# A change to a kernel

A Trainium2 kernel in raw Bass. Each change is traced through the code before it is run; then its result is given, and at the end why.

## The inputs

From the reference program:

~~~python
D_MODEL = 1024
BATCH = 1
SEQ = 256
DEPTH = 2
D_MIX = D_MODEL
D_FF = 2816
NSA_HEADS = 8
NSA_KV_GROUPS = 2
NSA_HEAD_DIM = 64
NSA_GROUP_SIZE = NSA_HEADS // NSA_KV_GROUPS
NSA_OUT = NSA_HEADS * NSA_HEAD_DIM
NSA_KV_DIM = NSA_KV_GROUPS * NSA_HEAD_DIM
CMP_BLOCK = 32
CMP_STRIDE = 16
SLC_BLOCK = 64
SLC_TOPK = 8
WINDOW = 512
Q_BLOCK = 128
POOL_WINDOWS = (2, 4, 8, 16)
POOL_GROUPS = 4
POOL_GROUP_DIM = 64
POOL_DIM = POOL_GROUPS * POOL_GROUP_DIM
GLA_HEADS = 4
GLA_KEY_DIM = 32
GLA_VAL_DIM = 64
GLA_GATE_RANK = 16
GLA_TAU = 16.0
GLA_CHUNK = 64
GLA_QK = GLA_HEADS * GLA_KEY_DIM
GLA_OUT = GLA_HEADS * GLA_VAL_DIM
IN_SPLITS = (NSA_OUT, NSA_KV_DIM, NSA_KV_DIM, NSA_KV_DIM, NSA_KV_DIM, NSA_KV_DIM, NSA_KV_DIM,
             3 * NSA_HEADS, POOL_DIM, GLA_QK, GLA_QK, GLA_OUT, GLA_GATE_RANK, GLA_OUT)
D_IN = NSA_OUT + 6 * NSA_KV_DIM + 3 * NSA_HEADS + POOL_DIM + 2 * GLA_QK + 2 * GLA_OUT + GLA_GATE_RANK
ALPHA = (2.0 * DEPTH) ** 0.25
LN_EPS = 1e-5
def setup_inputs(seed=0):
    out = dict(first_inputs(seed))
    for name, value in second_inputs(seed + 1).items():
        if name != "x":
            out[name + "_2"] = value
    return out
def setup_inputs(seed=0):
    import zlib
    import numpy as np
    out = dict(_drawn_inputs(seed))
    spreads = {}
    factors = {'cmp_pe': 3.684,
     'gla_ba': 3.363,
     'gla_norm_g': 3.501,
     'ada_b_2': 2.834,
     'ln_mix_b_2': 3.331,
     'ln_ffn_g_2': 8.388,
     'ln_ffn_b_2': 9.415,
     'mlstm_conv_b_2': 4.379,
     'mlstm_norm_w_2': 35.122,
     'mlstm_skip_2': 42.294,
     's5_lambda_re_2': 64.0,
     's5_lambda_im_2': 54.36,
     's5_b_re_2': 47.824,
     's5_b_im_2': 63.448,
     's5_c_re_2': 63.232,
     's5_c_im_2': 49.792,
     's5_log_dt_2': 40.752,
     's5_b_glu_2': 23.86,
     'ln_mix_g_2': 3.007}
    for name, (base, spread) in spreads.items():
        noise = np.random.default_rng([zlib.crc32(name.encode()), seed]).standard_normal(out[name].shape)
        drawn = base * np.exp(spread * noise) if base else spread * noise
        out[name] = __import__('jax').numpy.asarray(drawn.astype(out[name].dtype))
    for name, factor in factors.items():
        out[name] = (out[name] * factor).astype(out[name].dtype)
    return out
~~~

## The kernel

This version passes the check below. Parts that the changes do not touch are left out, as marked.

~~~python
from contextlib import ExitStack
import numpy as np
import concourse.bass as bass
from concourse import mybir
F32 = mybir.dt.float32
F32R = mybir.dt.float32r
U32 = mybir.dt.uint32
ALU = mybir.AluOpType
ACT = mybir.ActivationFunctionType
AX_X = mybir.AxisListType.X
P = 128
SEQ = 256
NT = SEQ // P
D = 1024
KD = D // P
DEPTH = 2
D_FF = 2816
CHUNK = 512
# ... lines 19 to 47 left out
SLOT = KD * CHUNK
# ... lines 49 to 81 left out
    at, cols, start = {}, [], 0
    for name, a in parts.items():
        a = np.asarray(a, np.float32)
        at[name] = (start, a.shape[1])
# ... lines 86 to 99 left out
        self.at = {n: i + 1 for i, n in enumerate(self.names)}
        assert len(self.at) == len(self.names)
        self.made = 0
    def inc(self, name, rep=0):
        assert self.at[name] + rep * len(self.names) == self.made + 1, (name, self.names[self.made % len(self.names)])
        self.made += 1
        return self.sem, 1
    def after(self, name, rep=0):
        return self.sem, rep * len(self.names) + self.at[name]
class Panel:
    def __init__(self, slot, landed, over, before):
        self.slot, self.landed, self.over, self.before = slot, landed, over, before
# ... lines 112 to 115 left out
    def take(self, slot=None, dmas=1, over=None):
        if slot is None:
            slot = self.next
            self.next = (slot + 1) % SLOTS
        self.landed[slot][0] += 16 * dmas
        if over is None:
            self.uses[slot] += 1
            over = self.freed[slot], self.uses[slot]
        before, self.over[slot] = self.over[slot], [over, over]
        return Panel(slot, self.landed[slot][0], over, [b for i, b in enumerate(before) if b is not None and b not in before[:i]])
    def take_place(self, place, over):
        slot, at = divmod(place, 2)
        self.landed[slot][at] += 16
        before, self.over[slot][at] = self.over[slot][at], over
# ... lines 130 to 132 left out
        self.place, self.landed, self.before = place, landed, before
# ... lines 134 to 142 left out
HALF = SLOT // 2
# ... lines 144 to 150 left out
def program(nc, A, out, const_at, stages, ctx):
    def sb(name, shape, dt=F32):
        return ctx.enter_context(nc.sbuf_tensor(name, shape, dt))
    def sem(name):
        return ctx.enter_context(nc.semaphore(name))
    psum = ctx.enter_context(nc.psum_tensor("psum", [P, 8, 512], F32))
    n_const = sum(n for _, n in const_at.values())
    consts = sb("consts", [P, n_const])
    def const(name):
        start, n = const_at[name]
        return consts[:, start:start + n]
    ident, ones = const("ident"), const("ones")
# ... lines 163 to 193 left out
    places = (("ring", [P, SLOTS, SLOT]), ("tail", [P, HALF]), ("xT", [P, KD, SEQ]), ("z", [P, NT, D]), ("arena", [P, ARENA]))
    with ExitStack() as named:
        ring, tail, xT, z, arena = (named.enter_context(nc.sbuf_tensor(n, shape, F32)) for n, shape in places)
    ring_r, tail_r, xT_r, z_r, arena_r = (sb(n + "_r", shape, F32R) for n, shape in places)
    class Carve:
        def __init__(self, start=0, end=ARENA, of=None):
            self.at, self.end, self.of = start, end, arena if of is None else of
        def take(self, *dims, parts=P):
            n = int(np.prod(dims))
            v = self.of[0:parts, self.at:self.at + n]
            self.at += n
            assert self.at <= self.end, (self.at, self.end)
            if len(dims) == 1:
                return v
            names = "abcd"[:len(dims)]
            return v.rearrange(f"p ({' '.join(names)}) -> p {' '.join(names)}", **dict(zip(names[1:], dims[1:])))
    cv = Carve()
# ... lines 211 to 286 left out
    mlV = Events(sem("ml_dve"), ["xl0", "lo0", "xl1", "xl2", "lo1"] +
# ... lines 288 to 291 left out
                  "hs00", "hs01", "hs02", "hs03", "yl00", "yl01", "mv1", "hn1", "hs10", "hs11", "yl02", "yl03",
                  "hs12", "hs13", "yl10", "yl11", "wl20", "wl21", "wl30", "wl31", "yl12", "yl13"])
    mlG = Events(sem("ml_pool"), ["zeros"] + [f"y{i}" for i in turned])
    S5_UNITS = 2 * KD
    def s5_pe_order():
        names = []
        for n in range(S5_UNITS + 1):
# ... lines 299 to 304 stand in the diff
                names.append(f"kb{k - 1}")
            if odd:
                names.append(f"ct{k}")
            elif k >= 2:
                names.append(f"y{k - 2}")
        return names + [f"y{KD - 1}"]
    def s5_act_order():
        names = ["bt4", "bt5"]
        for k in range(KD):
            if k + 1 < KD:
                names.append(f"phase{k + 1}")
            names.append(f"ct{k}")
            if k >= 1:
                names.append(f"kc{k - 1}")
            names.append(f"cr{k}")
            names += [f"abs{k + 1}", f"rot{k + 1}"] if k + 1 < KD else ["gelu0", "xh0"]
            if k == 0:
                names += ["bt6", "bt7"]
        return names + [f"kc{KD - 1}"]
    def s5_dve_order():
# ... lines 325 to 337 stand in the diff
                 ["ones", "bias", "up0", "up1", "up2", "gelu1", "xh1", "up3", "sig00", "sig01"] +
                 [f"up{i}" for i in range(4, 8)] + ["sig10", "sig11"])
    s5V = Events(sem("s5_dve"), ["lam_dt", "turn", "b_wide", "b_next", "angle0"] + s5_dve_order())
    s5G = Events(sem("s5_pool"), ["ct_clear"] + [n for k in range(KD) for n in (f"x{2 * k}", f"x{2 * k + 1}", f"c{k}")])
    rg = Ring(ring_freed)
    PN = {}
    def plan_ffn(key):
# ... lines 345 to 350 left out
    for st in stages:
# ... lines 352 to 373 left out
        elif st == "s5":
            for name in "sx":
                PN["s5", "scratch_" + name] = rg.take(dmas=0, over=s5P.after("y7") if name == "x" else s5G.after(f"x{S5_UNITS - 1}"))
            for i in range(4):
                PN["s5", "glu", i] = rg.take(i, over=s5P.after(("gate01", "val01", "gate11", "val11")[i]))
# ... lines 379 to 391 left out
        slot, at = divmod(pn.place, 2)
        n = pn.landed if e is None else e * STRIDE["landed"][slot][at] + pn.landed
        return (ring_landed, half_landed)[at][slot], n
    def place(pn, of=None):
        slot, at = divmod(pn.place, 2)
        return (ring if of is None else of)[:, slot, at * HALF:(at + 1) * HALF]
# ... lines 398 to 416 left out
    def start_sp(sp):
        sp.dma_start(ident, A["consts"][:, 0:P]).then_inc(consts_landed, 16)
# ... lines 419 to 463 left out
    def columns_act(act):
        act.wait_ge(param_cols, 4)
        act.copy(cols_a[:, :], psum[:, 0, 0:120]).then_inc(param_ready, 1)
        act.copy(cols_b[:, :], psum[:, 1, 0:110]).then_inc(param_ready, 1)
        act.copy(lam[:, :], psum[:, 2, 0:96]).then_inc(param_ready, 1)
        act.copy(pe_col[:, :, :], psum[:, 3, 0:4 * CMP_BLOCK].rearrange("p (v j) -> p v j", v=4)).then_inc(param_ready, 1)
# ... lines 470 to 480 left out
    def columns_dve(dve):
        dve.wait_ge(params_landed, NPARAM[0])
        dve.tensor_copy(lam_nat[64:96, :].rearrange("s (g p) -> s g p", g=2),
                        dt_nat[64:96, :].unsqueeze(2).to_broadcast([32, 2, S5_P])).then_inc(param_rows, 1)
    def start_pe(pe):
        pe.wait_ge(consts_landed, 16)
        for _ in range(8):
            pe.matmul(psum[:, 4, 0:P], ident, ident, start=True, stop=True)
# ... lines 489 to 491 left out
    def columns_pe(pe):
        pe.wait_ge(params_landed, NPARAM[0])
        pe.wait_ge(param_rows, 2)
        pe.transpose(psum[:, 0, 0:120], cols_a_nat[0:120, :], ident[0:120, 0:120]).then_inc(param_cols, 1)
        pe.transpose(psum[:, 1, 0:110], cols_b_nat[0:110, :], ident[0:110, 0:110]).then_inc(param_cols, 1)
        pe.transpose(psum[:, 2, 0:96], lam_nat[:, :], ident[0:96, 0:96]).then_inc(param_cols, 1)
        for v in range(4):
            last = pe.transpose(psum[:, 3, v * CMP_BLOCK:(v + 1) * CMP_BLOCK],
                                pe_nat[:, v, :, :].rearrange("j a d -> j (a d)"), ident[0:CMP_BLOCK, 0:CMP_BLOCK])
# ... lines 501 to 514 left out
    def copy_xT_act(act, q, t):
        for b in range(2):
# ... lines 517 to 520 left out
            act.copy(dst, psum[:, i, :].rearrange("p (k n) -> p k n", k=4)).then_inc(xT_ready, 1)
# ... lines 522 to 539 left out
    def split_xT_dve(dve, q, t):
        for b in range(2):
# ... lines 542 to 544 left out
            dve.tensor_tensor(xT_r[:, part[0], part[1]], psum[:, i, :].rearrange("p (k n) -> p k n", k=4),
                              xh[:, t, part[0], :], ALU.subtract).then_inc(xl_ready, 1)
# ... lines 547 to 549 left out
    def split_u_dve(dve, n, t):
        part = slice(t * P, (t + 1) * P)
        dve.wait_ge(xh_ready, NT * n + t + 1)
        dve.tensor_tensor(xT_r[:, :, part], xT[:, :, part], xh[:, t, :, :], ALU.subtract).then_inc(xl_ready, 2)
# ... lines 554 to 702 left out
        def __init__(self, key, tiles=NT, e=None):
# ... lines 704 to 723 left out
        def before(self, g, lag=2):
# ... lines 725 to 747 left out
    def ffn_pe(pe, r):
        key, e, tiles = r.key, r.e, r.tiles
# ... lines 750 to 758 left out
        def half_up(i):
            kind, c, j = half_of(i)
            low = place(PN[key, i], ring_r)
# ... lines 762 to 766 left out
            low = low.rearrange("p (k n) -> p k n", n=w)
# ... lines 768 to 839 left out
        def last_halves():
            q = [q for q in FFN_OF if FFN_OF[q] == r.n][0]
            last = range(FFN_HALVES - UPPERS, FFN_HALVES)
            for t in range(tiles):
                for i in last:
# ... lines 845 to 848 left out
                    low = place(PN[key, i], ring_r).rearrange("p (f n) -> p f n", n=D)
# ... lines 850 to 871 left out
        def half_down(i):
            f0 = half_of(i)[1]
            last_half = i == FFN_HALVES - 1
            low = place(PN[key, i], ring_r)
# ... lines 876 to 880 left out
            low = low.rearrange("p (f n) -> p f n", n=D)
# ... lines 882 to 909 left out
        def mod(c):
# ... lines 911 to 915 left out
            if v in (2, 5):
                row = 4 * l + 2 * (v // 3) + part
                pe.matmul(dst[0:1, :], ones[:, 0:1], ada_acc[:, :], start=True, stop=False)
                pe.matmul(dst[0:1, :], ident[0:8, row:row + 1], ada_gb[:, :], start=False, stop=True).then_inc(mod_done, 1)
# ... lines 920 to 971 left out
        before = PN[r.key, "upper"][i // 2].before if r.e is None and i < UPPERS else []
# ... lines 973 to 978 left out
    def lower_dve(dve, r, i):
        raw, low = place(PN[r.key, i]), place(PN[r.key, i], ring_r)
        dve.wait_ge(upper_ready, r.halves + (i + 1))
        dve.tensor_tensor(low, raw, upper[i % UPPERS], ALU.subtract).then_inc(lower_ready, 1)
# ... lines 983 to 989 left out
        tiles = r.tiles
# ... lines 991 to 1040 left out
    def ffn_dve(dve, step, r):
        tiles = r.tiles
# ... lines 1043 to 1054 left out
        def lower_h(c):
            nf = CHUNKS[c][1] // P
            for t in range(tiles):
                part = slice(4 * c, 4 * c + nf), slice(t * P, (t + 1) * P)
                dve.wait_ge(hT_ready, r.first + (tiles * c + t + 1))
                dve.tensor_tensor(r.hTl[:, part[0], part[1]],
                                  r.banks(c, t)[0][:, 0:nf * P].rearrange("p (f n) -> p f n", f=nf),
                                  r.hT[:, part[0], part[1]], ALU.subtract).then_inc(hL_ready, 1)
        has_mod = r.n is not None and r.n < 4
        for i in range(FFN_HALVES):
# ... lines 1065 to 1090 left out
                    ada(dve, step, r.n, UP_END[i], 0)
                    ada(dve, step, r.n, UP_END[i], 1)
            if r.n == 3 and "s5" in stages and i == UP_HALVES + 4:
                s5_turns_dve(dve, step)
            if r.n == 3 and "s5" in stages and i == UP_HALVES + 6:
                s5_discrete_dve(dve, step)
# ... lines 1097 to 1102 stand in the diff
            if r.last and i == 6:
                named_dve(dve, step)
            if r.last and UP_HALVES + 2 <= i < UP_HALVES + 8:
                summed_dve(dve, i - UP_HALVES - 2)
            if i in (UP_HALVES + 2, UP_HALVES + 3) and tiles == 1 and not r.last:
                gathered_dve(dve, r.e + 1, (i - UP_HALVES - 2,))
            if i in (UP_HALVES + 5, UP_HALVES + 6) and tiles == 1 and not r.last:
                gathered_lower_dve(dve, r.e + 1, (i - UP_HALVES - 5,))
    def ada(dve, step, n, c, j):
# ... lines 1112 to 1117 left out
        sums = ada_acc[:, j * (CHUNK // 2):(j + 1) * (CHUNK // 2)]
        for k in range(KD):
            src = ada_w[:, j, k, :]
            if k == 0:
                ins = dve.tensor_scalar(sums, src, cond[:, k:k + 1], None, ALU.mult)
            else:
                ins = dve.scalar_tensor_tensor(sums, src, cond[:, k:k + 1], sums, ALU.mult, ALU.add)
# ... lines 1125 to 1129 left out
    def mod_out(dve, n, c, sums):
# ... lines 1131 to 1134 left out
        if v in (2, 5):
# ... lines 1136 to 1138 left out
            dve.tensor_scalar(gate_row[0:1, j % 2, :], sums[0:1, :], 1.0, None, ALU.add).then_inc(mod_ready, 1)
        else:
            bias = cols_b[:, l * 48 + a * 4:l * 48 + a * 4 + 4]
            dve.scalar_tensor_tensor(mod_col[:, l, v, part * 4:part * 4 + 4], sums[:, 0:4],
# ... lines 1143 to 1164 left out
    cv = Carve()
# ... lines 1166 to 1199 left out
    cv = Carve(cv.at, of=arena_r)
# ... lines 1201 to 1203 left out
    out_upper = [arena_r[:, out_at + j * HALF:out_at + (j + 1) * HALF].rearrange("p (k n) -> p k n", n=CHUNK) for j in range(3)] + \
                [tail_r[:, :].rearrange("p (k n) -> p k n", n=CHUNK)]
    def out_half(l, j, of=None):
        slot = (ring if of is None else of)[:, PN["mix", l, "out", j // 2].slot, (j % 2) * HALF:(j % 2 + 1) * HALF]
# ... lines 1208 to 1218 left out
    def out_low_dve(dve, l, j):
        dve.wait_ge(*outH.after(f"w{j}", l))
        dve.tensor_tensor(out_half(l, j, ring_r), out_half(l, j), out_upper[j], ALU.subtract).then_inc(*outL.inc(f"w{j}", l))
    def bank(i):
        return psum[:, i, :]
# ... lines 1224 to 1250 left out
    def mix_acc(t):
        first = 0 if t == 0 else 6
        return psum[:, first:first + 2, :].rearrange("p b n -> p (b n)")
    def mix_pe(pe, l, q):
# ... lines 1255 to 1269 left out
        def scores(i):
# ... lines 1271 to 1277 left out
            for j in range(nr):
                for g in range(GROUPS):
                    rows_ = group_rows(g)
# ... lines 1281 to 1308 left out
        def mixed(t, i, ks):
# ... lines 1310 to 1313 left out
            for k in ks:
                high, low = out_upper[2 * i + k // 4][:, k % 4, :], out_half(l, 2 * i + k // 4, ring_r)[:, k % 4, :]
# ... lines 1316 to 1430 left out
        for pair in range(2):
# ... lines 1432 to 1434 left out
            for i in (2 * pair, 2 * pair + 1):
                dst = half(0, pair)[group_rows(i % 2), :]
                mm = pe.matmul(dst[:, P:SEQ], u_sb[:, 1, i * HD:(i + 1) * HD], bands[:, i, SEQ:SEQ + P], start=False, stop=True,
                               skip_group_check=True)
# ... lines 1439 to 1560 left out
    def mix_dve(dve, step, l):
# ... lines 1562 to 1573 left out
        dve.tensor_tensor_scan(gl_b, const("gla_go"), gl_min, 0.0, ALU.mult, ALU.add).then_inc(*mixV.inc("gl_b", l))
# ... lines 1575 to 1594 left out
        for n, (of, first) in enumerate(((5, SEQ), (4, 0), (5, 0))):
# ... lines 1596 to 1664 left out
        dve.tensor_tensor(vblk[:, :, :, :].rearrange("p r g d -> p g r d"),
# ... lines 1666 to 1668 left out
                          .to_broadcast([P, GROUPS, REP, HD]), ALU.mult).then_inc(*mixV.inc("vblk", l))
# ... lines 1670 to 1712 left out
        def low_o(t):
            dve.wait_ge(*mixA.after(f"oT{t}", l))
            dve.tensor_tensor(xT_r[:, 0:REP, t * P:(t + 1) * P], bank(1 + 2 * t).rearrange("p (r n) -> p r n", r=REP),
                              xh[:, t, 0:REP, :], ALU.subtract).then_inc(*mixedL.inc(f"oT{t}", l))
# ... lines 1717 to 1757 left out
    def out_raw(i, j, of=None):
# ... lines 1759 to 1781 left out
    def out_lower_dve(dve, i, j):
        dve.wait_ge(*mlA.after(f"wh{i}{j}"))
        dve.tensor_tensor(out_raw(i, j, ring_r), out_raw(i, j), out_high(i, j), ALU.subtract).then_inc(*mlV.inc(f"wl{i}{j}"))
# ... lines 1785 to 1829 left out
    def ml_half(j, of=None):
# ... lines 1831 to 1841 left out
    def ml_lower_dve(dve, j):
        dve.wait_ge(*mlA.after(f"up{j}"))
        dve.tensor_tensor(ml_half(j, ring_r), ml_half(j), ml_upper[j % 2], ALU.subtract).then_inc(*mlV.inc(f"lo{j}"))
# ... lines 1845 to 1853 left out
    def ml_split_dve(dve, i):
        k, n = ml_part(i)
        dve.wait_ge(*mlA.after(f"xh{i}"))
        dve.tensor_tensor(xT_r[:, k, n], xT[:, k, n], ml_xh[:, k, n], ALU.subtract).then_inc(*mlV.inc(f"xl{i}"))
    def mlstm_pe(pe):
# ... lines 1859 to 1874 left out
        def first_products():
            dst, low = fill_bank("in0"), ml_half(0, ring_r)
# ... lines 1877 to 1894 left out
        for j in range(1, 2 * NP2):
            dst = fill_bank(f"in{j}")
            pe.wait_ge(*mlV.after(f"lo{j}"))
            low = ml_half(j, ring_r)
# ... lines 1899 to 1909 left out
        for which, src in enumerate((xc, xm)[::-1]):
            for ct in range(ML_T):
# ... lines 1912 to 1915 left out
                rows_ = slice(32 * (ct % 4), 32 * (ct % 4 + 1))
# ... lines 1917 to 2098 left out
    def mlstm_dve(dve, step):
# ... lines 2100 to 2103 left out
        def build_bd(buf, w, name):
            dve.tensor_tensor(block_diag(buf),
                              w.unsqueeze(2).to_broadcast([P, ML_T, P // QKV_BLOCK, QKV_BLOCK]),
                              const("blk4").unsqueeze(1).unsqueeze(3).to_broadcast([P, ML_T, P // QKV_BLOCK, QKV_BLOCK]),
                              ALU.mult).then_inc(*mlV.inc(name))
        for j in range(NP2):
# ... lines 2110 to 2124 left out
            if j == 6:
                for o in range(QKV_BLOCK):
                    ins = dve.tensor_scalar(ml_spread[:, o, :].rearrange("p (n i) -> p n i", i=QKV_BLOCK),
                                            const("blk4").unsqueeze(2).to_broadcast([P, P // QKV_BLOCK, QKV_BLOCK]),
                                            const("lane4")[:, o:o + 1], None, ALU.mult)
# ... lines 2130 to 2134 left out
        for o in range(QKV_BLOCK):
            by_o = qkv_w[:, :, :, o].rearrange("p i t -> p (i t)").unsqueeze(2).to_broadcast([P, 3 * ML_T, 2 * ML_HEADS])
# ... lines 2137 to 2164 left out
        dve.tensor_tensor(gts[:, :, :], bank(7)[:, 0:2 * 2 * ML_HEADS].rearrange("p (t g) -> p t g", t=NT),
                          gate_b[:, :].unsqueeze(1).to_broadcast([P, NT, 2 * ML_HEADS]), ALU.add).then_inc(*mlV.inc("gts"))
# ... lines 2167 to 2170 left out
        dve.scalar_tensor_tensor(logf[:, :, :], gts[:, :, ML_HEADS:], 0.0, logf[:, :, :], ALU.min, ALU.subtract)\
# ... lines 2172 to 2175 left out
        link(dve.tensor_tensor(ml_a[:, :, :], gts[:, :, 0:ML_HEADS], f_ps, ALU.subtract))
        for b in PN["ml", "scratch_s"].before:
            dve.wait_ge(*b)
        for t in range(NT):
            ins = dve.tensor_tensor(diag[:, t, :, :], ident.unsqueeze(1).to_broadcast([P, ML_HEADS, P]),
                                    ml_a[:, t, :].unsqueeze(2).to_broadcast([P, ML_HEADS, P]), ALU.mult)
# ... lines 2182 to 2185 left out
        causal = const("causal")[:, P:2 * P].unsqueeze(1).to_broadcast([P, ML_HEADS, P])
# ... lines 2187 to 2216 left out
        def normalized(t, ins):
# ... lines 2218 to 2223 left out
            for hh in range(ML_HEADS):
                ins = dve.tensor_scalar(hn[:, t, hh * ML_HD:(hh + 1) * ML_HD], bank(VALUE_BANKS[t * ML_HEADS + hh]),
                                        ml_mv[:, t, hh, 0:1], ml_rs[:, t, hh:hh + 1], ALU.subtract, ALU.mult)
# ... lines 2227 to 2264 left out
                own = slice(4 * i, 4 * i + 4), slice(t * P, (t + 1) * P)
                pool.tensor_tensor(xc[:, own[0], own[1]], xc[:, own[0], own[1]], sz[:, own[0], own[1]], ALU.mult)\
                    .then_inc(*mlG.inc(f"y{t}{i}"))
    QUAD = 4
    TURN = 6.2831850
    PAIRS = SEQ // 2
# ... lines 2271 to 2276 stand in the diff
    c_part = cv.take(2, QUAD, 2 * S5_H)
    assert cv.at <= 3 * HALF
    sig = Carve(2 * HALF).take(2 * NT, CHUNK)
    cv = Carve(3 * HALF)
    BT = cv.take(2, 2, KD, P)
    CT = cv.take(2, 3, QUAD, 2 * S5_H)
    h_parts_end = 2 * FT * SEQ
    assert cv.at <= h_parts_end
    cv = Carve(h_parts_end)
    rot_even = cv.take(2, QUAD, PAIRS)
    phase = cv.take(QUAD, PAIRS)
    CT_next = cv.take(2, 3, QUAD, 2 * S5_H)
    glu_ones = Carve(cv.at, of=arena_r).take(P, parts=1)
    assert cv.at + P <= y_end - HALF
    glu_hi = [of.rearrange("p (k n) -> p k n", n=CHUNK) for of in
              (tail_r[:, :], arena_r[:, 3 * HALF:4 * HALF], arena_r[:, 4 * HALF:5 * HALF], arena_r[:, 0:HALF])]
    bias_hi, bias_low = arena_r[0:1, y_end:y_end + HALF], arena_r[0:1, y_end - HALF:y_end]
    y_row = y_sum[:, :, :].rearrange("p t d -> p (t d)")
    b_wide, b_next = (row.rearrange("p (a s g h) -> p a s g h", a=2, s=S5_T, g=2) for row in (y_row, arena[:, y_end:y_end + HALF]))
    z_row = z[:, :, :].rearrange("p t d -> p (t d)")
    b_nat = z_row[:, 0:1024].rearrange("p (a s h) -> p a s h", a=2, s=S5_T)
    whole_first, whole = (psum[:, b, :].rearrange("p (j n) -> p j n", n=PAIRS) for b in (3, 4))
    steps = const("steps").rearrange("p (m i) -> p i m", i=2)[:, 0, :]
    b_t1, b_t2 = [z_row[:, 1024 + 512 * i:1536 + 512 * i].rearrange("p (s h) -> p s h", s=S5_T) for i in range(2)]
    cv = Carve(ada_w_end)
    lam_dt, turn, l_mag, l_sin, l_cos, l_abs, l_kr, l_ki, l_den, l_t1, l_t2, l_mag2, l_lr, l_kr2, l_ki2 = (
        cv.take(S5_T) for _ in range(15))
# ... lines 2304 to 2311 left out
    def s5_discrete_act(act):
        act.wait_ge(*s5V.after("lam_dt"))
        act.activation(l_mag, lam_dt, ACT.Exp).then_inc(*s5A.inc("mag"))
        act.wait_ge(*s5V.after("turn"))
# ... lines 2316 to 2319 left out
        act.activation(l_mag2, lam_dt, ACT.Exp, scale=2.0).then_inc(*s5A.inc("mag2"))
    def s5_turns_dve(dve, step):
# ... lines 2322 to 2325 left out
        dve.tensor_tensor(lam_dt, l_re, l_abs, ALU.mult).then_inc(*s5V.inc("lam_dt"))
        link(dve.scalar_tensor_tensor(l_t1, l_im, 1.0 / (2.0 * np.pi), l_abs, ALU.mult, ALU.mult))
        link(dve.tensor_scalar(l_t2, l_t1, ROUND, ROUND, ALU.add, ALU.subtract))
        dve.tensor_tensor(turn, l_t1, l_t2, ALU.subtract).then_inc(*s5V.inc("turn"))
# ... lines 2330 to 2333 left out
    def s5_discrete_dve(dve, step):
# ... lines 2335 to 2339 left out
        link(dve.tensor_scalar(l_cos, l_lr, 1.0, None, ALU.subtract))
        link(dve.tensor_tensor(l_sin, l_sin, l_mag, ALU.mult))
        for out_, p_, q_, op in ((l_kr, l_re, l_im, ALU.add), (l_ki, l_im, l_re, ALU.subtract)):
# ... lines 2343 to 2346 left out
            else:
                link(dve.tensor_tensor(out_, l_t2, l_t1, ALU.subtract))
            link(dve.tensor_tensor(out_, out_, l_den, ALU.mult))
        for out_, other, op in ((l_kr2, l_ki, ALU.subtract), (l_ki2, l_kr, ALU.add)):
# ... lines 2351 to 2353 left out
    def s5_scale_b_dve(dve, step, piece):
# ... lines 2355 to 2360 left out
        kr, ki = (v.unsqueeze(2).to_broadcast([P, S5_T, S5_H]) for v in ((l_kr, l_ki), (l_kr2, l_ki2))[later])
        own = const("b_own").unsqueeze(1).unsqueeze(3).to_broadcast([P, S5_T, 2, S5_H])
        dve.tensor_tensor(b_t1, kr, b_nat[:, part, :, :], ALU.mult)
        link(dve.tensor_tensor(b_t2, ki, b_nat[:, 1 - part, :, :], ALU.mult))
        link(dve.tensor_tensor(b_t1, b_t1, b_t2, ALU.add if part else ALU.subtract))
        ins = dve.tensor_tensor(wide[:, part, :, :, :], b_t1.unsqueeze(2).to_broadcast([P, S5_T, 2, S5_H]), own, ALU.mult)
        if part == 0:
            link(ins)
        else:
            ins.then_inc(*s5V.inc(("b_wide", "b_next")[later]))
            dve.wait_ge(*s5V.after(("b_wide", "b_next")[later]))
    def s5_states():
        s, xs = (slot_of(PN["s5", name]) for name in ("scratch_s", "scratch_x"))
        return (s.rearrange("p (i a j n) -> p i a j n", i=8, a=2, j=2),
                xs.rearrange("p (i a j n) -> p i a j n", i=2, a=4, j=QUAD))
    def s5_unit(n):
        k, u = divmod(n, 2)
        return k, (rot_even, rot_odd)[k % 2][:, :, 2 * u:2 * u + 2, :], slice(2 * u, 2 * u + 2)
# ... lines 2379 to 2385 stand in the diff
        sp.wait_ge(halves_used, 5 * FFN_HALVES)
        for i, part in enumerate(("re", "im")):
            src = A[f"s5_c_{part}_2"][0].rearrange("(t g) h p -> (g h) t p", g=KD)
            for copy in range(2):
                sp.dma_start(c_nat[:, i, :, copy * S5_P:(copy + 1) * S5_P], src).then_inc(c_landed, 16)
        sp.wait_ge(x_ready, NT * 8)
# ... lines 2392 to 2398 left out
    def s5_pool(pool, step):
        scanned, prods = s5_states()
        pool.wait_ge(halves_used, 5 * FFN_HALVES)
        pool.memset(CT[:, :, :, :, :], 0.0).then_inc(*s5G.inc("ct_clear"))
        for b in PN["s5", "scratch_x"].before:
            pool.wait_ge(*b)
        for n in range(S5_UNITS):
            k, r, j = s5_unit(n)
            pool.wait_ge(*s5V.after(f"scan{n}"))
            if k >= 2 and n % 2 == 0:
                pool.wait_ge(*s5P.after(f"y{k - 2}"))
            pool.tensor_tensor(prods[:, k % 2, 0:2, j, :], scanned[:, n % 8], both(r[:, 0]), ALU.mult)
            pool.tensor_tensor(prods[:, k % 2, 2:4, j, :], scanned[:, n % 8], both(r[:, 1]), ALU.mult).then_inc(*s5G.inc(f"x{n}"))
# ... lines 2412 to 2415 left out
            if k >= 1:
                pool.wait_ge(*s5G.after(f"c{k - 1}"))
# ... lines 2418 to 2420 left out
            pool.tensor_tensor(after[:, 1:3], after[:, 1:3], c_part, ALU.subtract).then_inc(*s5G.inc(f"c{k}"))
    def s5_angles(act, k):
        if k > 0:
            act.wait_ge(*s5A.after(f"rot{k - 1}"))
        for j in range(QUAD):
            turns = turn[:, QUAD * k + j:QUAD * k + j + 1]
# ... lines 2427 to 2429 left out
    def s5_angle_dve(dve, k):
        dve.wait_ge(*s5A.after(f"phase{k}"))
        dve.scalar_tensor_tensor(phase, whole if k > 0 else whole_first, ROUND, phase, ALU.subtract, ALU.subtract)\
           .then_inc(*s5V.inc(f"angle{k}"))
    def s5_rotations(act, k):
        r = (rot_even, rot_odd)[k % 2]
        act.wait_ge(*s5V.after(f"angle{k}"))
        if k >= 2:
            act.wait_ge(*s5V.after(f"w{2 * k - 3}"))
            act.wait_ge(*s5G.after(f"x{2 * k - 3}"))
# ... lines 2440 to 2443 left out
    def s5_copy_b(act, i):
        act.wait_ge(*s5P.after(f"bt{i}"))
        half, which = divmod(i, 4)
        act.copy(BT[:, which // 2, which % 2, 4 * half:4 * half + 4, :], bank(turned_b(i)).rearrange("p (k n) -> p k n", n=P))\
           .then_inc(*s5A.inc(f"bt{i}"))
    def s5_act(act, step):
        def place_c(k):
            act.wait_ge(*s5P.after(f"ct{k}"))
            if k == 0:
                act.wait_ge(*s5G.after("ct_clear"))
            if k >= 2:
                act.wait_ge(*s5P.after(f"y{k - 2}"))
            for g in range(2):
                own = slice(g * S5_P, (g + 1) * S5_P)
                for v, (part, sign) in enumerate(((0, 1.0), (1, -1.0), (0, -1.0))):
                    src = bank(7)[own, part * P:(part + 1) * P].rearrange("p (j g h) -> p j g h", j=QUAD, g=2)
                    ins = act.mul(CT[own, k % 2, v, :, g * S5_H:(g + 1) * S5_H], src[:, :, g, :], sign)
            ins.then_inc(*s5A.inc(f"ct{k}"))
        def scaled_c(k):
            act.wait_ge(*s5A.after(f"ct{k}"))
            for j in range(QUAD):
                ins = act.mul(CT_next[:, k % 2, :, j, :], CT[:, k % 2, :, j, :], l_lr[:, QUAD * k + j:QUAD * k + j + 1])
            ins.then_inc(*s5A.inc(f"cr{k}"))
        def copy_kernel(k):
            act.wait_ge(*s5P.after(f"kb{k}"))
# ... lines 2469 to 2493 left out
        glu_upper_act(act, 3, s5G.after(f"x{S5_UNITS - 1}"))
        gate_sig(act, 0, 0)
        gate_sig(act, 0, 1)
        glu_upper_act(act, 4, s5P.after("gate01"))
        glu_upper_act(act, 5, None)
        glu_upper_act(act, 6, s5P.after("val01"))
        glu_upper_act(act, 7, None)
        gate_sig(act, 1, 0)
    def gelu(act, half):
        k1 = KD // 2 * (half + 1)
        act.wait_ge(*s5V.after(f"y{k1 - 1}"))
# ... lines 2505 to 2508 left out
    def glu_place(i, of):
        pn = PN["s5", "glu", i // 2]
        return of[:, pn.slot, (i % 2) * HALF:(i % 2 + 1) * HALF].rearrange("p (k n) -> p k n", n=CHUNK)
# ... lines 2512 to 2518 left out
    def glu_lower_dve(dve, i):
        dve.wait_ge(*s5A.after(f"up{i}"))
        dve.tensor_tensor(glu_place(i, ring_r), glu_place(i, ring), glu_high(i), ALU.subtract).then_inc(*s5V.inc(f"low{i}"))
    def gate_sig(act, h_, t):
        act.wait_ge(*s5P.after(f"gate{h_}{t}"))
        act.wait_ge(*s5G.after(f"c{KD - 1}"))
        act.activation(sig[:, 2 * h_ + t, :], glu_sum(2 * h_, t), ACT.Sigmoid).then_inc(*s5A.inc(f"sig{h_}{t}"))
    def s5_dve(dve, step):
        scanned, _ = s5_states()
        def skip_u(k):
            dve.wait_ge(*s5P.after(f"y{k}"))
            steps_of = xT[:, k, :].rearrange("p (m i) -> p m i", i=2)
            dve.scalar_tensor_tensor(steps_of, steps_of, col_a("s5_d", k),
# ... lines 2532 to 2567 stand in the diff
            dve.tensor_tensor(xT_r[:, part, :], xT[:, part, :], glu_xh[:, part, :], ALU.subtract).then_inc(*s5V.inc(f"xl{half}"))
        low_x(0)
        skip_u(KD - 2)
        glu_lower_dve(dve, 0)
        skip_u(KD - 1)
        low_x(1)
        glu_lower_dve(dve, 1)
        dve.wait_ge(*s5A.after("bias"))
        dve.tensor_tensor(bias_low, z_row[0:1, :], bias_hi, ALU.subtract).then_inc(*s5V.inc("bias_low"))
# ... lines 2577 to 2583 left out
    def gated_dve(dve, step, h_, t):
# ... lines 2585 to 2591 left out
        dve.wait_ge(*s5P.after(f"val{h_}{t}"))
# ... lines 2593 to 2595 left out
    def s5_turn_b_pe(pe):
        pe.wait_ge(*s5V.after("angle0"))
# ... lines 2598 to 2606 left out
    def turn_b(pe, i):
        half, which = divmod(i, 4)
        for k in range(4):
            s0 = QUAD * (4 * half + k)
            mm = pe.transpose(bank(turned_b(i))[:, k * P:(k + 1) * P],
                              (b_wide, b_next)[which // 2][:, which % 2, s0:s0 + QUAD, :, :].rearrange("p s g h -> p (s g h)"),
                              ident)
        mm.then_inc(*s5P.inc(f"bt{i}"))
# ... lines 2615 to 2617 left out
    def s5_pe(pe):
        _, prods = s5_states()
        x_at = xT[:, :, :].rearrange("p k (m i) -> p k i m", i=2)
        def channels(j):
            return slice(32 * j, 32 * j + 32)
        def outputs(k):
            pe.wait_ge(*s5G.after(f"x{2 * k + 1}"))
            if k < 2:
                pe.wait_ge(*s5A.after("bt7"))
            else:
                pe.wait_ge(*s5V.after(f"y{k - 2}"))
            even, odd = (bank(6 - k % 2)[:, i * PAIRS:(i + 1) * PAIRS] for i in range(2))
            for i, v in enumerate((0, 1, 1, 2)):
                for j in range(QUAD):
                    pe.matmul(even[channels(j), :], CT[:, k % 2, v, j, :], prods[:, k % 2, i, j, :], start=i == 0, stop=i == 3)
            pe.wait_ge(*s5A.after(f"kc{k}"))
            pe.matmul(odd, kernel_0[:, k % 2, :], x_at[:, k, 1, :], start=True, stop=True)
            pe.wait_ge(*s5G.after(f"c{k}"))
            for i, v in enumerate((0, 1, 1, 2)):
                for j in range(QUAD):
                    mm = pe.matmul(odd[channels(j), :], CT_next[:, k % 2, v, j, :], prods[:, k % 2, i, j, :],
                                   start=False, stop=True, skip_group_check=True)
            mm.then_inc(*s5P.inc(f"y{k}"))
        def turn_c(k):
            if k == 0:
                pe.wait_ge(c_landed, 16 * 4)
                pe.wait_ge(*s5V.after("k_zero"))
            elif k == 1:
                pe.wait_ge(*s5A.after("ct0"))
            for i in range(2):
                mm = pe.transpose(bank(7)[:, i * P:(i + 1) * P], c_nat[:, i, k, :], ident)
            mm.then_inc(*s5P.inc(f"ct{k}"))
        def same_step(k):
            pe.wait_ge(*s5A.after(f"ct{k}"))
            if k >= 1:
                pe.wait_ge(*s5A.after(f"kc{k - 1}"))
            for part in range(2):
                for j in range(QUAD):
                    mm = pe.matmul(bank(7)[channels(j), SEQ + 32 * j:SEQ + 32 * j + 32],
                                   b_wide[:, part, QUAD * k + j, :, :].rearrange("p g h -> p (g h)"), CT[:, k % 2, part, j, :],
                                   start=part == 0, stop=part == 1)
            mm.then_inc(*s5P.inc(f"kb{k}"))
# ... lines 2660 to 2682 stand in the diff
                        pe.wait_ge(*s5A.after(f"bt{i - 2}"))
                    turn_b(pe, i)
            if (odd or n == S5_UNITS) and k >= 1:
                same_step(k - 1)
            if odd:
                turn_c(k)
            elif k >= 2:
                outputs(k - 2)
        def value(p, t, half, x_low, w_low, first=False):
            of = xT_r if x_low else glu_xh
            w = glu_place(2 * p + half, ring_r) if w_low else glu_high(2 * p + half)
            for k in range(KD // 2):
                pe.matmul(glu_sum(p, t), of[:, KD // 2 * half + k, t * P:(t + 1) * P], w[:, k, :],
                          start=first and k == 0, stop=False)
        def biased(p, t):
            h_, is_value = divmod(p, 2)
            c0 = (1 - is_value) * D + h_ * CHUNK
            pe.wait_ge(*s5V.after("bias_low"))
            pe.matmul(glu_sum(p, t), glu_ones, bias_hi[:, c0:c0 + CHUNK], start=False, stop=False)
            pe.matmul(glu_sum(p, t), glu_ones, bias_low[:, c0:c0 + CHUNK], start=False, stop=True)\
              .then_inc(*s5P.inc(f"{('gate', 'val')[is_value]}{h_}{t}"))
        pe.wait_ge(*s5V.after("scan14"))
# ... lines 2705 to 2708 left out
        pe.wait_ge(*s5V.after("xl0"))
# ... lines 2710 to 2712 left out
        pe.wait_ge(*s5V.after("low0"))
# ... lines 2714 to 2718 left out
        pe.wait_ge(*s5V.after("xl1"))
        for t in range(NT):
            value(0, t, 1, True, False)
        pe.wait_ge(*s5V.after("low1"))
# ... lines 2723 to 2725 left out
        for p, tiles in ((1, (0, 1)), (2, (0,)), (3, (0,)), (2, (1,)), (3, (1,))):
            for t in tiles:
# ... lines 2728 to 2731 left out
                for half in range(2):
                    pe.wait_ge(*s5V.after(f"low{2 * p + half}"))
# ... lines 2734 to 2741 left out
    def route_pe(pe, q):
# ... lines 2743 to 2754 left out
        pe.matmul(bank(6)[:, 0:EXPERTS], const("upto"), r_sel[:, 0, :], start=True, stop=True)
        pe.matmul(bank(6)[:, EXPERTS:2 * EXPERTS], ones, r_sel[:, 0, :], start=True, stop=False)
        pe.matmul(bank(6)[:, EXPERTS:2 * EXPERTS], const("upto"), r_sel[:, 1, :], start=False, stop=True)
# ... lines 2758 to 2764 left out
    def route_dve(dve, step):
# ... lines 2766 to 2768 left out
        def largest(values, v, one):
            link(dve.tensor_reduce(v, values, AX_X, ALU.max))
            link(dve.tensor_tensor(r_eq, values, v.to_broadcast(wide), ALU.is_ge))
            link(dve.scalar_tensor_tensor(r_eq, numbers, -float(EXPERTS), r_eq, ALU.add, ALU.mult))
            link(dve.tensor_reduce(r_at, r_eq, AX_X, ALU.min))
            link(dve.scalar_tensor_tensor(one, numbers, -float(EXPERTS), r_at.to_broadcast(wide), ALU.add, ALU.is_equal))
        numbers = const("experts").unsqueeze(1).to_broadcast(wide)
# ... lines 2776 to 2785 left out
        dve.tensor_tensor(r_e, r_v2, r_v1, ALU.subtract).then_inc(routed, 1)
# ... lines 2787 to 2792 left out
        link(dve.tensor_scalar(r_rank[:, :, 0:EXPERTS], r_cum, 1.0, None, ALU.subtract))
# ... lines 2794 to 2800 left out
        dve.tensor_tensor(r_g1, r_one, r_w1.to_broadcast(wide), ALU.mult)
        link(dve.tensor_tensor(r_g2, r_two, r_w2.to_broadcast(wide), ALU.mult))
        dve.tensor_tensor(expert_gate[:, :, :], r_g1, r_g2, ALU.add).then_inc(moe_added, 1)
        dve.wait_ge(moe_added, 1)
    def named_dve(dve, step):
# ... lines 2806 to 2808 left out
        numbers = const("experts").unsqueeze(1).to_broadcast(wide)
        link(dve.scalar_tensor_tensor(r_row, numbers, float(P), r_rank[:, :, 0:EXPERTS], ALU.mult, ALU.add))
        link(dve.memset(r_row[:, :, EXPERTS - 1:EXPERTS], 0.0))
        for i, one in enumerate((r_one, r_two)):
# ... lines 2813 to 2821 left out
    def pick_dve(dve, e):
        slots = const("steps")[:, 0:P]
# ... lines 2824 to 2827 left out
    def spread_dve(dve):
        slots = const("steps")[:, 0:P]
# ... lines 2830 to 2832 left out
    def index_pe(pe, e):
        pe.wait_ge(pick_ready, e + 1)
        for t in range(NT):
            mm = pe.matmul(bank(7)[:, 0:1], pick[:, t, :], const("token")[:, t:t + 1], start=t == 0, stop=t == NT - 1)
# ... lines 2837 to 2869 left out
    def gathered_lower_dve(dve, e, parts=(0, 1)):
        for part in parts:
            ks = slice(4 * part, 4 * part + 4)
            dve.wait_ge(xgh_ready, 2 * e + part + 1)
            dve.tensor_tensor(xgl[:, ks, :], xu[:, ks, :], xg[:, ks, :], ALU.subtract).then_inc(xg_ready, 1)
# ... lines 2875 to 2948 left out
    def last_dve(dve, step):
# ... lines 2950 to 2952 left out
        def added(t, half):
            part = z[:, t, half * 512:(half + 1) * 512]
            dve.wait_ge(last_scattered, NT * half + t + 1)
            link(dve.scalar_tensor_tensor(part, bank((6, 4)[half] + t), late_gate[:, t, EXPERTS:EXPERTS + 1], part,
                                          ALU.mult, ALU.add))
# ... lines 2958 to 2975 left out
        for half in range(2):
            cols = slice(half * 512, (half + 1) * 512)
            dve.wait_ge(half_copied, 2 * EXPERTS + (half + 1))
            dve.tensor_tensor(y_low[:, cols], y_scaled[:, cols], y_part[:, cols], ALU.subtract).then_inc(half_lowered, 1)
# ... lines 2980 to 3070 left out
        for st, earlier, later in zip(stages, [""] + stages, stages[1:] + [""]):
# ... lines 3072 to 3151 left out
        for st, earlier, later in zip(stages, [""] + stages, stages[1:] + [""]):
# ... lines 3153 to 3220 left out
        for st, earlier, later in zip(stages, [""] + stages, stages[1:] + [""]):
# ... lines 3222 to 3279 left out
~~~

## The check

Each version is built for the chip and then run in the instruction-level simulator with its race detector on. The run must end, and the outputs must be finite and agree with the reference within bounds. A version can fail by a data race, a semaphore race, a deadlock, NaN or inf, wrong values, a read of memory that it has not written, or a refusal by the build. The simulator fills memory that was never written with NaN and refuses most reads of bytes that still belong to an earlier tile. The race detector takes semaphore waits and drains, with what follows from them, as order. Queue order serves between TensorE's matmuls and transposes, except in the row-tile case below; on another engine it does not order a compute instruction's write after an earlier compute instruction's read, whatever the distance. It also counts as data races, when nothing orders them, two engines on one PSUM bank and 32-partition quadrant, reads included; two matmuls from different row tiles of one tiling mode into one bank and quadrant; and two Pool instructions in which different Q7 cores both read or both write the same 16 partitions, the cores being counted from each operand's start partition. A wait on an engine's compute instruction covers its earlier compute instructions. Most reads of SBUF or PSUM bytes last written under another tensor's name are refused, padding included.

## Change 1, to the kernel above

~~~diff
--- before.py
+++ after.py
@@ -299,6 +299,8 @@
             k, odd = divmod(n, 2)
             if n < S5_UNITS:
                 names.append(f"bu{n}")
+            if n > 0:
+                names.append(f"sum{n - 1}")
             if n in (0, 2):
                 names += [f"bt{4 + n}", f"bt{5 + n}"]
             if (odd or n == S5_UNITS) and k >= 1:
@@ -325,13 +327,14 @@
         names = ["k_zero"]
         for n in range(S5_UNITS):
             k, odd = divmod(n, 2)
-            names += [f"w{n}", f"in{n}"]
+            names.append(f"w{n}")
             if odd and k + 1 < KD:
                 names.append(f"angle{k + 1}")
-            names.append(f"scan{n}")
+            if n > 0:
+                names.append(f"scan{n - 1}")
             if odd and k >= 2:
                 names.append(f"y{k - 2}")
-        return names + ["xl0", f"y{KD - 2}", "low0", f"y{KD - 1}", "xl1", "low1", "bias_low"] + [f"low{i}" for i in range(2, 8)]
+        return names + [f"scan{S5_UNITS - 1}", "xl0", f"y{KD - 2}", "low0", f"y{KD - 1}", "xl1", "low1", "bias_low"] + [f"low{i}" for i in range(2, 8)]
     s5P = Events(sem("s5_pe"), [f"bt{i}" for i in range(4)] + s5_pe_order() +
                  ["gate00", "gate01", "val00", "val01", "gate10", "val10", "gate11", "val11"])
     s5A = Events(sem("s5_act"), ["dt", "mag", "abs", "cos", "mag2", "phase0", "abs0", "rot0"] + [f"bt{i}" for i in range(4)] + s5_act_order() +
@@ -1097,6 +1100,7 @@
             if r.n == 4 and "s5" in stages and UP_HALVES + 4 <= i < UP_HALVES + 8:
                 s5_scale_b_dve(dve, step, i - UP_HALVES - 4)
             if r.n == 4 and "s5" in stages and i == UP_HALVES + 8:
+                dve.tensor_scalar(minus, ident, -1.0, None, ALU.mult)
                 s5_angle_dve(dve, 0)
             if i == 4 * 4 and tiles == 1 and not r.last:
                 index_dve(dve, r.e + 1)
@@ -2271,6 +2275,8 @@
     rot_odd = Carve().take(2, QUAD, PAIRS)
     glu_xh = Carve(HALF, of=arena_r).take(KD, SEQ)
     c_nat = Carve(HALF).take(2, KD, P)
+    by_sin = Carve(HALF // 2).take(2, 2, 2, PAIRS)
+    minus = const("gla_keep")
     cv = Carve(2 * HALF)
     by_cos = cv.take(2, 2, 2, PAIRS)
     kernel_0 = cv.take(2, P)
@@ -2379,7 +2385,9 @@
     def both(r):
         return r.unsqueeze(1).to_broadcast([P, 2, 2, PAIRS])
     def driven(n):
-        return psum[:, 2 * (n % 2):2 * (n % 2) + 2, 0:SEQ].rearrange("p j (a n) -> p a j n", a=2)
+        return psum[:, n % 2, :].rearrange("p (j a n) -> p a j n", j=2, a=2)
+    def added(n):
+        return psum[:, 2 + n % 2, :].rearrange("p (a n) -> p a n", a=2)
     def lam_of(v, k, n):
         return v[:, QUAD * k:QUAD * (k + 1)].unsqueeze(1).unsqueeze(3).to_broadcast([P, n, QUAD, 2 * S5_H])
     def s5_sp(sp):
@@ -2532,36 +2540,36 @@
                                      bank(6 - k % 2)[:, 0:SEQ].rearrange("p (i m) -> p m i", i=2),
                                      ALU.mult, ALU.add)\
                .then_inc(*s5V.inc(f"y{k}"))
+        def scan(n):
+            dve.wait_ge(*s5P.after(f"sum{n}"))
+            if n >= 8:
+                dve.wait_ge(*s5G.after(f"x{n - 8}"))
+            for jj in range(2):
+                state = 2 * n + jj
+                mag = l_mag2[:, state:state + 1].to_broadcast([P, PAIRS])
+                for i in range(2):
+                    ins = dve.tensor_tensor_scan(scanned[:, n % 8, i, jj, :], mag, added(n)[:, 1 - i, jj * PAIRS:(jj + 1) * PAIRS], 0.0, ALU.mult, ALU.add)
+            ins.then_inc(*s5V.inc(f"scan{n}"))
         for b in PN["s5", "scratch_s"].before:
             dve.wait_ge(*b)
         dve.wait_ge(*s5A.after("bt3"))
         dve.memset(bank(7)[:, SEQ:SEQ + P], 0.0).then_inc(*s5V.inc("k_zero"))
         for n in range(S5_UNITS):
             (k, r, _), bu = s5_unit(n), driven(n)
-            cosines = by_cos[:, n % 2]
             dve.wait_ge(*s5P.after(f"bu{n}"))
             if n % 2 == 0:
                 dve.wait_ge(*s5A.after(f"rot{k}"))
             if n >= 2:
-                dve.wait_ge(*s5V.after(f"in{n - 2}"))
-            dve.tensor_tensor(cosines, bu, both(r[:, 0]), ALU.mult)
-            dve.tensor_tensor(bu, bu, both(r[:, 1]), ALU.mult).then_inc(*s5V.inc(f"w{n}"))
-            dve.wait_ge(*s5V.after(f"w{n}"))
-            dve.tensor_tensor(bu[:, 1], cosines[:, 0], bu[:, 1], ALU.add)
-            dve.tensor_tensor(bu[:, 0], cosines[:, 1], bu[:, 0], ALU.subtract).then_inc(*s5V.inc(f"in{n}"))
+                dve.wait_ge(*s5P.after(f"sum{n - 2}"))
+            dve.tensor_tensor(by_cos[:, n % 2], bu, both(r[:, 0]), ALU.mult)
+            dve.tensor_tensor(by_sin[:, n % 2], bu, both(r[:, 1]), ALU.mult).then_inc(*s5V.inc(f"w{n}"))
             if n % 2 and k + 1 < KD:
                 s5_angle_dve(dve, k + 1)
-            dve.wait_ge(*s5V.after(f"in{n}"))
-            if n >= 8:
-                dve.wait_ge(*s5G.after(f"x{n - 8}"))
-            for jj in range(2):
-                state = QUAD * k + 2 * (n % 2) + jj
-                mag = l_mag2[:, state:state + 1].to_broadcast([P, PAIRS])
-                for i in range(2):
-                    ins = dve.tensor_tensor_scan(scanned[:, n % 8, i, jj, :], mag, bu[:, 1 - i, jj, :], 0.0, ALU.mult, ALU.add)
-            ins.then_inc(*s5V.inc(f"scan{n}"))
+            if n > 0:
+                scan(n - 1)
             if n % 2 and k >= 2:
                 skip_u(k - 2)
+        scan(S5_UNITS - 1)
         def low_x(half):
             part = slice(KD // 2 * half, KD // 2 * (half + 1))
             dve.wait_ge(*s5A.after(f"xh{half}"))
@@ -2660,23 +2668,35 @@
         def inputs(n):
             k, u = divmod(n, 2)
             if n >= 2:
-                pe.wait_ge(*s5V.after(f"scan{n - 2}"))
+                pe.wait_ge(*s5V.after(f"w{n - 2}"))
             if n == KD:
                 pe.wait_ge(*s5A.after("bt7"))
             for i in range(2):
                 for j in range(2):
                     rows_ = channels(2 * u + j)
-                    pe.matmul(driven(n)[:, i, j, :], BT[rows_, 0, i, k, :], x_at[rows_, k, 0, :], start=True, stop=True)
+                    pe.matmul(driven(n)[:, i, j, :], BT[rows_, 0, i, k, :], x_at[rows_, k, 0, :],
+                              start=i == 0 and j == 0, stop=True, skip_group_check=True)
                 for j in range(2):
                     rows_ = channels(2 * u + j)
                     mm = pe.matmul(driven(n)[:, i, j, 1:PAIRS], BT[rows_, 1, i, k, :], x_at[rows_, k, 1, 0:PAIRS - 1],
                                    start=False, stop=True, skip_group_check=True)
             mm.then_inc(*s5P.inc(f"bu{n}"))
+        def sums(n):
+            pe.wait_ge(*s5V.after(f"w{n}"))
+            if n >= 2:
+                pe.wait_ge(*s5V.after(f"scan{n - 2}"))
+            for a in range(2):
+                cosines, sines = (of.rearrange("p j n -> p (j n)") for of in (by_cos[:, n % 2, 1 - a], by_sin[:, n % 2, a]))
+                pe.matmul(added(n)[:, a, :], ident, cosines, start=True, stop=False)
+                mm = pe.matmul(added(n)[:, a, :], ident if a else minus, sines, start=False, stop=True)
+            mm.then_inc(*s5P.inc(f"sum{n}"))
         pe.wait_ge(*s5A.after("bt3"))
         for n in range(S5_UNITS + 1):
             k, odd = divmod(n, 2)
             if n < S5_UNITS:
                 inputs(n)
+            if n > 0:
+                sums(n - 1)
             if n in (0, 2):
                 for i in (4 + n, 5 + n):
                     if n == 2:
~~~

### Trace

1. The hunks in order.
 - `s5_pe_order` gains `sum{n-1}` after `bu{n}`.
 - `s5_dve_order` loses `in{n}`, moves `scan{n-1}` one trip later and puts `scan15` after the loop.
 - `ffn_dve` gains a write of `minus` ahead of `s5_angle_dve(dve, 0)`.
 - `by_sin` is carved at `HALF // 2` of the arena, and `minus` names the constant `gla_keep`.
 - `driven(n)` becomes one bank, `n % 2`; `added(n)` is bank `2 + n % 2`.
 - `s5_dve` writes the sine products to SBUF and scans from `added`.
 - `inputs` waits on `w{n-2}` and has one start per unit; `sums` is new on TensorE.

2. Event orders. `Events.inc` asserts the order in which names are made.
 - TensorE at n=0 makes `bu0`, then `bt4`, `bt5`. At n=1 it makes `bu1`, `sum0`, then the `kb`/`ct` names. At n=16 only `sum15` precedes the rest. `if n > 0: sums(n - 1)` stands directly after `inputs(n)`, as in the list.
 - VectorE at n=0 makes `w0`. At n=1 it makes `w1`, `angle1`, `scan0`; at n=5 it makes `w5`, `angle3`, `scan4`, `y0`. After the loop comes `scan15`, then `xl0`. The code agrees trip by trip.

3. Can the waits form a cycle?
 - `sums(0)` waits on `w0`, which needs `bu0` and `rot0`. `scan(0)` waits on `sum0`, and VectorE issues it after `w1`, which needs `bu1`; TensorE makes `bu1` before `sum0`.
 - At n=8, `inputs(8)` waits on `w6`, and `sums(7)` waits on `w7` and `scan5`. VectorE's `w8` waits on `bu8` and `sum6`, then `scan(7)` on `sum7`. Each awaited name lies earlier in both lists.
 - At n=9, `scan(8)` also waits on Pool's `x0`, which follows `scan0`.
 - At the end, `sums(15)` waits on `w15` and `scan13`; `scan(15)` waits on `sum15` and `x7`. No cycle is seen in the printed lines.

4. Sizes in the arena. `HALF` is 8·512/2 = 2048 elements. `rot_odd` takes 2·4·128 = 1024, so 0 to 1024. `by_sin` takes 2·2·2·128 = 1024, so 1024 to 2048. `c_nat` starts at 2048. The new buffer fits the gap exactly. The later overwrite through `glu_hi[3]`, `arena_r[:, 0:HALF]`, begins with `glu_upper_act(act, 3, s5G.after(f"x{S5_UNITS - 1}"))`; `x15` follows `scan15`, which follows `sum15`, the last read of `by_sin`. The previous contents of 1024 to 2048 belong to left-out lines.

5. Reuse of `by_cos` and `by_sin`. Slot n % 2 is rewritten at n by VectorE after `dve.wait_ge(*s5P.after(f"sum{n - 2}"))`, and `sum{n-2}` is the last matmul reading that slot. The read side waits on `w{n}`, whose increment rides on the second multiply, so it covers the first. Both directions are ordered.

6. Values of `sums`. For a=1 the bank gets `by_cos[:, n % 2, 0] + by_sin[:, n % 2, 1]`; for a=0 it gets `by_cos[..., 1] - by_sin[..., 0]` through `minus`. The removed lines computed the same two. Each a has its own `start=True` and closes before the next one starts, so the bank-wide clear by a=1 leaves a=0's data in place. The scan reads `added(n)[:, 1 - i, ...]`, and state `2 * n + jj` equals the old `QUAD * k + 2 * (n % 2) + jj`. The scan has one PSUM input, which is legal.

7. Bank use by `added`. `sums(n)` waits on `scan{n-2}` before rewriting bank 2 + n % 2. Bank 3 also holds `whole_first`, read for `angle0`, which VectorE issues before `w0`; `sums` waits on `w0`. Whether bank 2 or 3 has other users in `turned_b` lies in left-out lines.

8. `minus` is written by VectorE before `angle0`, hence before any `w` that TensorE waits on, and under the `consts` name. Whether `gla_keep` is 128 wide or has a later reader is left out.

9. Now `inputs`. Does folding j into one bank keep the matmuls ordered? Old `driven(n)` was `psum[:, 2 * (n % 2):2 * (n % 2) + 2, 0:SEQ]` with j as the bank index. For n=0, j=0 wrote bank 0 and j=1 wrote bank 1. New `psum[:, n % 2, :].rearrange("p (j a n) -> p a j n", j=2, a=2)` puts both in bank 0: j=0 in columns 0–255, j=1 in columns 256–511.

10. The operands: `rows_ = channels(2 * u + j)` is `slice(32*(2u+j), ...+32)`. For n=0 (u=0), j=0 reads `BT` and `x_at` on partitions 0–31 and j=1 on partitions 32–63. K is 32, and `BT[rows_, 0, i, k, :]` has 128 columns, so each output covers all four quadrants. The row tile follows the operands' start partition, so j=0 and j=1 are row tiles 0 and 32 of one tiling mode.

11. What orders these two? Inside the loops there is no wait: the sequence is (i=0, j=0), (i=0, j=1), then the two accumulating ones with the same row tiles, then i=1. Only queue order stands between them. The Trainium skill's PSUM page says that different row tiles may not access the same bank at the same time and that software must keep them apart; it measured error 1004, or silently wrong sums, for such writes into one bank and quadrant. Disjoint columns do not help, since the hazard is per bank and quadrant. The TensorE page adds that matmuls on distinct row groups start about 4 ns apart.

12. Does another unit avoid it? n=1 (u=1) uses rows 64–95 and 96–127, both into bank 1. n=15 has the same pair in bank 1. Every unit has the conflict, from `bu0` on. The single start, `start=i == 0 and j == 0`, relies on the j=0 matmul clearing the bank before j=1 writes, which is again across row tiles. Done in order, the values would be right, since the cleared bits make each first write overwrite.

13. Weighing. Events, waits, arena space and signs close in the printed lines. The conflict of steps 9–11 is certain on every schedule and is met at the first unit, at the second matmul of `inputs(0)`: two row tiles write bank 0, same quadrants, with nothing but queue order between them. The check counts that pair as a data race. The unseen width and readers of `gla_keep` rank below. The forecast is a data race on the PSUM bank.

Verdict before the run: it fails with a data race (chance of passing: 4 in 100).

### Result

The version failed with a data race.

~~~text
PsumBankConflict: PSUM bank conflict (core 0): PE WRITE(psum) and the earlier PE WRITE(psum) both use PSUM bank 0, partitions 0-31, and nothing orders them: the earlier instruction is PE instruction #6975 and engine PE is only synchronized with PE instructions through #6974. PSUM collision: two Tensor Engine matmuls from different row tiles (stationary operands at SBUF partitions 0 and 32, tiling mode 32x128) write the same PSUM bank quadrant (partitions 0-127 and 0-127) without ordering. The PE array runs different row tiles of one tiling mode concurrently; on trn2 this is NRT error 1004 (PSUM_COLLISION) at 4 or more fp32 columns per matmul and silently wrong sums at 1-2 columns.
Prior Instruction I-15307 :  PE Matmult wait:S[s5_act]>=12 out=[dt.float32@psum_set:[[4096, 128], [1, 128]]] in=[dt.float32@xT_set:[[2048, 32], [2, 128]], dt.float32@arena_set+6144:[[18480, 32], [1, 128]]] start_tensor_calc=True stop_tensor_calc=True tile_size=(32, 128) tile_position=(0, 0) 
Current Instruction I-15308 :  PE Matmult out=[dt.float32@psum_set+256:[[4096, 128], [1, 128]]] in=[dt.float32@xT_set+65536:[[2048, 32], [2, 128]], dt.float32@arena_set+597504:[[18480, 32], [1, 128]]] start_tensor_calc=False stop_tensor_calc=True tile_size=(32, 128) tile_position=(32, 0) 
~~~

## Trying a fix

Step 11 found it: tiling mode 32x128, stationary operands at SBUF partitions 0 and 32, bank 0. I-15307 is `inputs(0)` at i=0, j=0; I-15308, at `psum_set+256`, is j=1. One completion wait between row tiles is needed; it keeps one bank per unit.

~~~diff
--- before.py
+++ after.py
@@ -299,5 +299,5 @@
             k, odd = divmod(n, 2)
             if n < S5_UNITS:
-                names.append(f"bu{n}")
+                names += [f"bh{n}", f"bu{n}"]
             if n > 0:
                 names.append(f"sum{n - 1}")
@@ -2672,14 +2672,14 @@
             if n == KD:
                 pe.wait_ge(*s5A.after("bt7"))
-            for i in range(2):
-                for j in range(2):
-                    rows_ = channels(2 * u + j)
+            for j in range(2):
+                rows_ = channels(2 * u + j)
+                if j == 1:
+                    pe.wait_ge(*s5P.after(f"bh{n}"))
+                for i in range(2):
                     pe.matmul(driven(n)[:, i, j, :], BT[rows_, 0, i, k, :], x_at[rows_, k, 0, :],
                               start=i == 0 and j == 0, stop=True, skip_group_check=True)
-                for j in range(2):
-                    rows_ = channels(2 * u + j)
                     mm = pe.matmul(driven(n)[:, i, j, 1:PAIRS], BT[rows_, 1, i, k, :], x_at[rows_, k, 1, 0:PAIRS - 1],
                                    start=False, stop=True, skip_group_check=True)
-            mm.then_inc(*s5P.inc(f"bu{n}"))
+                mm.then_inc(*s5P.inc((f"bh{n}", f"bu{n}")[j]))
         def sums(n):
             pe.wait_ge(*s5V.after(f"w{n}"))
~~~

All four j=0 matmuls of a unit share one row tile and finish before the four of j=1 begin; the only start still comes first. The added event precedes `bu{n}` in both list and code, so counts agree and no cycle arises. `w{n - 2}` orders reuse of the bank. The main risk is a fault hidden until now, in the width or other readers of `gla_keep`, or in left-out users of banks 2 and 3. Chance of passing: 80 in 100.

The patched version passed the check.

The pass confirms that ordering the two row tiles through a completion wait closes the race; the patched version was not run on a chip. It cures the fault and keeps one bank per unit and the two-unit buffering. It gives up the overlap of the two row tiles inside a unit. "One completion wait between row tiles is needed" is too strong: a separate bank for each j, with reuse ordered, would also serve.

## Why change 1 failed

The deciding rule comes from the Trainium skill's PSUM page: different row tiles of one tiling mode may not write one bank and quadrant unordered. Before the change, `2 * (n % 2) + j` gave each j its own bank, so the pair needed no wait.

A chip would be harmed: the PSUM page measured error 1004 at 4 or more fp32 columns, and these matmuls write 128 or 127.

The trace in hindsight. Steps 9 to 11 decided it, and step 13 placed the fault at the right matmul.

One small falsehood: step 2 has TensorE at n=1 make "`bu1`, `sum0`, then the `kb`/`ct` names"; with k=0 the test `k >= 1` fails, so only `ct0` follows. The order still agrees.

Steps 4, 7 and 8 left open the earlier arena contents, other users of banks 2 and 3, and the width and readers of `gla_keep`. The patched version keeps `added`, `by_sin` and `minus`, so its pass settles these for the check. The trace named no second fault, and the run showed none.

To carry over. When a change packs outputs of small-K matmuls into fewer PSUM banks, check the start partitions of their operands: matmuls from different row tiles of one tiling mode need separate banks (or quadrants), or a wait or an explicit drain between them, even with disjoint columns.
